# A change to a kernel

A Trainium2 kernel in raw Bass. Each change is traced through the code before it is run; then its result is given, and at the end why.

## The inputs

From the reference program:

~~~python
D_MODEL = 1024
BATCH = 1
SEQ = 512
DEPTH = 2
N_MIXERS = 4
RMS_EPS = 1e-6
LN_EPS = 1e-5
SSD_EXPAND = 2
SSD_D_INNER = SSD_EXPAND * D_MODEL
SSD_HEAD_DIM = 64
SSD_N_HEADS = SSD_D_INNER // SSD_HEAD_DIM
SSD_N_GROUPS = 8
SSD_HEADS_PER_GROUP = SSD_N_HEADS // SSD_N_GROUPS
SSD_D_STATE = 128
SSD_CONV = 4
SSD_CHUNK = 128
SSD_BC_DIM = SSD_N_GROUPS * SSD_D_STATE
SSD_CONV_DIM = SSD_D_INNER + 2 * SSD_BC_DIM
SSD_IN_DIM = SSD_D_INNER + SSD_CONV_DIM + SSD_N_HEADS
CONF_WIDTH = D_MODEL
CONF_KERNEL = 31
LRU_WIDTH = 1280
LRU_BLOCK = 256
LRU_N_BLOCKS = LRU_WIDTH // LRU_BLOCK
LRU_CONV = 4
LRU_C = 8.0
SGU_CHUNK = 128
SGU_FFN = 4 * D_MODEL
SGU_HALF = SGU_FFN // 2
SGU_GROUPS = 8
SGU_GROUP_DIM = SGU_HALF // SGU_GROUPS
FFN_HIDDEN = 2816
FFN_CONV = 3
_first_inputs = first_inputs
_narrow_inputs = first_inputs
DEPTH_2 = 1
MEM_LEN = 256
MLA_HEADS = 8
QK_NOPE = 64
QK_ROPE = 32
V_HEAD = 64
Q_LORA = 256
KV_LORA = 256
ROPE_THETA = 10000.0
Q_BLOCK = 128
S5_GROUP_CH = 16
def setup_inputs(seed=0):
    out = dict(first_inputs(seed))
    for name, value in second_inputs(seed + 1).items():
        if name != "x":
            out[name + "_2"] = value
    return out
def setup_inputs(seed=0):
    import zlib
    import numpy as np
    out = dict(_drawn_inputs(seed))
    spreads = {}
    factors = {}
    for name, (base, spread) in spreads.items():
        noise = np.random.default_rng([zlib.crc32(name.encode()), seed]).standard_normal(out[name].shape)
        drawn = base * np.exp(spread * noise) if base else spread * noise
        out[name] = __import__('jax').numpy.asarray(drawn.astype(out[name].dtype))
    for name, factor in factors.items():
        out[name] = (out[name] * factor).astype(out[name].dtype)
    return out
~~~

## The kernel

This version passes the check below. Parts that the changes do not touch are left out, as marked.

~~~python
from contextlib import ExitStack
import numpy as np
import concourse.bass as bass
from concourse import mybir
F32 = mybir.dt.float32
F32R = mybir.dt.float32r
BF16 = mybir.dt.bfloat16
I32 = mybir.dt.int32
ALU = mybir.AluOpType
ACT = mybir.ActivationFunctionType
AX = mybir.AxisListType
P = 128
T = 512
D = 1024
NK = D // P
TC = T // P
NSLOT = 2
NBANK = 4
SLOT = 8 * 512
PAD = 3
D_INNER, HEADS, CONV_DIM = 2048, 32, 4096
FFN, FFN_TILES = 2816, 22
CONF_TAPS = 31
# ... lines 24 to 30 left out
class Count:
    def __init__(self, start=0):
        self.s, self.dyn, self.per, self.s0 = start, 0, 0, 0
    @property
    def v(self):
        return self.s + self.dyn
    def inc(self, k=1):
        self.s += k
    def enter(self, i, per):
        self.s0, self.per, self.dyn = self.s, per, i * per
    def leave(self, n):
        assert self.s - self.s0 == self.per, (self.s - self.s0, self.per)
        self.s, self.dyn = self.s0 + n * self.per, 0
def at(ap, i):
    return ap[:, i, :] if isinstance(i, int) else ap[:, bass.ds(i, 1), :].squeeze(1)
def col(ap, i):
    return ap[:, i:i + 1] if isinstance(i, int) else ap[:, bass.ds(i, 1)]
# ... lines 48 to 80 left out
def build(nc, A, out):
    ctx = ExitStack()
    with ctx:
# ... lines 84 to 89 left out
        def sem(name):
            return ctx.enter_context(nc.semaphore(name))
# ... lines 92 to 101 left out
        par.add("dw_w", A["b_dw_w"][0].rearrange("k (n p) -> (k n) p", p=P))
        for name in ("dw_b", "ln_g", "ln_b", "pw2_b"):
            par.add(name, rows_of(A["b_" + name][0]))
        for name in ("q_norm_g", "kv_norm_g", "s5_d", "ln1_g", "ln1_b", "mem_ln_g", "mem_ln_b", "ln2_g", "ln2_b"):
            par.add(name, rows_of(A[name + "_2"][0]))
        for name in ("s5_a_re", "s5_a_im"):
            par.add(name, A[name + "_2"][0].rearrange("(n two) p -> n (two p)", two=2))
        NPB = par.blocks
        NPB_TILES = -(-NPB // 4)
        ident = sb("ident", [P, P])
        ones = sb("ones", [P, P])
        tri = sb("tri", [P, P])
        stri = sb("stri", [P, P])
        kc = sb("kc", [P, 4])
        pcol = sb("pcol", [P, NPB * P])
        hT = sb("hT", [P, NK, T])
        uT, uT_r = sb2("uT", [P, NK, T])
        sq, sq_r = sb2("sq", [P, NK, T])
        wring, wlo = zip(*[sb2(f"wring{r}", [P, SLOT]) for r in range(NSLOT)])
# ... lines 121 to 127 stand in the diff
            n = int(np.prod(shape))
            if dt == BF16:
                n = (n + 1) // 2
            a = top[0]
            top[0] += n
            assert top[0] <= ARENA, (top[0], ARENA)
            ap = arena[:, a:a + n]
            if dt != F32:
                ap = ap.bitcast(dt)
            if len(shape) == 2:
                ap = ap.rearrange("p (a b) -> p a b", b=shape[1])
            elif len(shape) == 3:
                ap = ap.rearrange("p (a b c) -> p a b c", b=shape[1], c=shape[2])
            return ap
        def carve_r(*shape):
            a = top[0]
            ap = carve(*shape)
            r = arena_r[:, a:top[0]]
            return ap, r if len(shape) == 1 else r.rearrange("p (a b) -> p a b", b=shape[1])
        def pcols(name, i, n=1):
            return cols(pcol, par.base[name] + i, n)
        def pc(name, i=0):
            return col(pcol, par.base[name] + i)
        tp = [ctx.enter_context(nc.psum_tensor(f"tp{i}", [P, T], F32)) for i in range(NBANK)]
        mp = [ctx.enter_context(nc.psum_tensor(f"mp{i}", [P, T], F32)) for i in range(4)]
        w_ready = [sem(f"w_ready{r}") for r in range(NSLOT)]
        tile_done = sem("tile_done")
        tile_evac = sem("tile_evac")
# ... lines 156 to 165 left out
        dve_chain = sem("dve_chain")
# ... lines 167 to 177 left out
        top[0] = 0
# ... lines 179 to 203 left out
        top[0] = ARENA - NSLOT * SLOT
        flat = lambda b: b[:].rearrange("p a b -> p (a b)")
        whi = [carve_r(SLOT) for _ in range(NSLOT)]
        wdhi = [(flat(uT), flat(uT_r)), (flat(sq), flat(sq_r))]
        u_lo, u_hi = (uT, uT_r), (sq, sq_r)
        h_lo = (hT, uT_r)
        top[0] = NBANK * T + 16 * T
        yhi = carve_r(16, T)
        top[0] = NBANK * T
        y_lo = carve_r(16, T)
        top[0] = NBANK * T
        ffa = carve(FFN_TILES, T)
        sgate = [carve(T) for _ in range(2)]
        ffhi = carve_r(FFN_TILES, T)
        top[0] = NBANK * T
        ff_lo = carve_r(FFN_TILES, T)
        top[0] = NBANK * T
        hg = carve(NK, T + CONF_TAPS - 1)
        glu_a = [carve(T) for _ in range(2)]
        glu_b = [carve(T) for _ in range(2)]
# ... lines 224 to 229 stand in the diff
        hq = carve(2, T)
        hkv = carve(2, T)
        us, us_r = carve_r(4, T)
        cosT = carve(T)
        sinT = carve(T)
        kro = carve(T)
        krr = carve(T)
        sc_consts = carve(4 + 64)
        second_top = top[0]
        posi = carve(T, dt=I32)
        ang = carve(T)
        turns = carve(T)
        wkr = carve(NK, 64)
        assert top[0] <= ARENA - NSLOT * SLOT
        top[0] = second_top
# ... lines 245 to 256 left out
        wuq = uT[:, 0:3, :].rearrange("p a b -> p (a b)").rearrange("p (k n) -> p k n", n=768)
        wrot = uT[:, 3, :].rearrange("p (k h n) -> p k h n", k=2, n=32)
        wukv = uT[:, 4:8, :].rearrange("p a b -> p (a b)").rearrange("p (k n) -> p k n", n=1024)
        S5T = 16
        top[0] = second_top
# ... lines 262 to 281 left out
        ct5 = [uT[:, k, :] for k in range(2)]
        st5 = [uT[:, 2 + k, :] for k in range(2)]
        pr5 = [uT[:, 4 + k, :] for k in range(4)]
        top[0] = ARENA - 4 * T
        us_hi, us_lo = carve_r(4, T), (us, us_r)
        top[0] = ARENA - NK * T
        gm_hi, gm_lo = carve_r(NK, T), (gm, gm_r)
        top[0] = NBANK * T
# ... lines 290 to 306 left out
        top[0] = 0
        wgu = (wring[0], wring[1], flat(uT), flat(sq))
# ... lines 309 to 342 left out
        top[0] = 0
# ... lines 344 to 349 left out
        top[0] = 0
# ... lines 351 to 379 left out
            "actturned",
            "actT",
            "down",
            "y0", "y1",
            "scattered",
        )}
        gathered = [sem(f"gathered{b}") for b in range(2)]
        fin_in = sem("fin_in")
        fin_ready = sem("fin_ready")
        var_ready, rs_ready = sem("var_ready"), sem("rs_ready")
        wait_taken = sem("wait_taken")
        moe_row = sem("moe_row")
        moe_again = sem("moe_again")
        block = ctx.enter_context(nc.Block())
        GPER = {"pe": 13, "act": 15, "dve": 20}
# ... lines 395 to 400 stand in the diff
        dend_ready = sem("dend_ready")
        def phase_end(eng, me, ph):
            ph.inc()
            eng.drain().then_inc(done[me], 1)
            for other in done:
                if other != me:
                    eng.wait_ge(done[other], ph.v)
        @block.sync
        def _(sp):
            tiles = Count()
            state = {"slots": 0, "last": 0}
            def slot(n_tiles, parts):
                r = state["slots"] % NSLOT
                if state["slots"] >= NSLOT:
                    sp.wait_ge(tile_done, tiles.v - state["last"])
                for dst, src in parts(wring[r]):
                    sp.dma_start(dst, src).then_inc(w_ready[r], 16)
                state["slots"] += 1
                state["last"] = n_tiles
                tiles.inc(n_tiles)
            def loop(n, slots_per, tiles_per, body):
                sp.wait_ge(tile_done, tiles.s - state["last"])
                state["last"] = tiles_per // slots_per
                s0 = state["slots"]
# ... lines 425 to 428 left out
                state["slots"] = s0 + n * slots_per
            def thirds(w, k, c0, n):
                def parts(ring):
# ... lines 432 to 435 left out
                    return [(dst[:, a:b, :], src[:, a:b, :]) for a, b in zip(cuts, cuts[1:])]
# ... lines 437 to 520 left out
            def quarter(w, k, c0, n):
                def parts(ring):
# ... lines 523 to 525 left out
                    return [(dst[:, :, a:b], src[:, :, a:b]) for a, b in zip(cuts, cuts[1:])]
# ... lines 527 to 538 left out
            for two in range(2):
                half = slice(64 * two, 64 * two + 64)
# ... lines 541 to 599 left out
            with sp.Else():
                sp.nop()
# ... lines 602 to 613 left out
        def _(pool):
            ph = Count()
            chain = Count()
            def link(ins):
                chain.inc()
                ins.then_inc(pool_chain, 1)
                pool.wait_ge(pool_chain, chain.v)
# ... lines 621 to 647 left out
            for n in range(2 * TC):
                before = TOK_TILES + 2 * n if n < TC else RES_TILES + 2 * (n - TC)
                pool.wait_ge(tile_evac, before + 2)
# ... lines 651 to 660 left out
            def m_gather(n, b, q):
                wait(moe["conv"], n + 1)
                wait(moe["turned"], n - 1)
                pool.nop().then_inc(wait_taken, 1)
                G.indirect_dma_start(out=xe[b], out_offset=None, in_=xtab,
                                     in_offset=bass.IndirectOffsetOnAxis(ap=sidx[q], axis=0)).then_inc(gathered[b], 16)
            def m_scatter(n, b, q):
# ... lines 668 to 670 left out
                pool.nop().then_inc(wait_taken, 1)
# ... lines 672 to 696 left out
            with pool.Else():
                pool.nop()
# ... lines 699 to 701 left out
        def _(pe):
            ph = Count()
            tiles = Count()
            slots = Count()
            nsq, nstat = Count(), Count()
            nw, nx = Count(), Count()
            def slot_wait():
                r = slots.s % NSLOT
                pe.wait_ge(w_ready[r], 48 * (slots.s // NSLOT + 1) + 48 // NSLOT * slots.dyn)
                slots.inc()
# ... lines 712 to 716 left out
            def tile(mms, lo=0, hi=P, n=T):
                b = tp[tiles.s % NBANK]
                if tiles.s >= NBANK:
                    pe.wait_ge(tile_evac, tiles.v - NBANK + 1)
# ... lines 721 to 724 left out
            def turn(srcs):
                b = tp[tiles.s % NBANK]
                if tiles.s >= NBANK:
                    pe.wait_ge(tile_evac, tiles.v - NBANK + 1)
                for k, src in enumerate(srcs):
                    m = src.shape[0]
                    n = src.shape[1]
                    ins = nc.tensor.transpose(b[0:n, k * P:k * P + m], src, ident[0:m, 0:m])
# ... lines 733 to 739 left out
            def proj_split(k, xhi, x, hi, order, fresh=False, each=None):
                r = slots.s % NSLOT
                slots.inc()
                n = len(order) * P
                parts = [b[:, 0:k * n].rearrange("p (k n) -> p k n", n=n) for b in (hi[r][1], wlo[r])]
                xparts = (xhi[1], x[1])
                for t, m in enumerate(order):
                    b = tp[tiles.s % NBANK]
                    pe.wait_ge(tile_evac, tiles.v - NBANK + 1)
                    for kk in range(k):
                        if t == 0 and kk in (0, -(-k // 2)):
                            pe.wait_ge(wlo_ready, nw.v + 1)
                            nw.inc()
                        if t == 0 and fresh:
                            pe.wait_ge(xlo_ready, nx.s + kk + 1)
                        for q, (wp, xp) in enumerate(((0, 0), (0, 1), (1, 0))):
                            ins = nc.tensor.matmul(b[:], parts[wp][:, kk, m * P:(m + 1) * P], xparts[xp][:, kk, :],
                                                   start=kk == 0 and q == 0, stop=kk == k - 1 and q == 2)
                    ins.then_inc(tile_done, 1)
                    tiles.inc()
                    if each is not None:
                        each(t)
            def proj_pairs(xs):
                w = slot_wait()[:, :].rearrange("p (k n) -> p k n", n=512)
                for m in (0, 2, 1, 3):
                    tile([(w[:, kk, m * P:(m + 1) * P], xs[:, kk, :]) for kk in range(NK)])
# ... lines 766 to 780 left out
            def ssd_group(g, b, feed):
# ... lines 782 to 784 left out
                for ct in range(2):
                    for c in range(TC):
                        ins = nc.tensor.transpose(mp[ct][:, c * P:(c + 1) * P], xg[b][:, ct, c * P:(c + 1) * P], ident[:])
                    ins.then_inc(core["pe"], 1)
                for c in range(TC):
                    ins = nc.tensor.transpose(mp[2][:, c * P:(c + 1) * P], bg[b][:, c * P:(c + 1) * P], ident[:])
                ins.then_inc(core["pe"], 1)
                for c in range(TC):
                    s = slice(c * P, (c + 1) * P)
# ... lines 794 to 809 left out
                for ct in range(2):
                    for c in range(TC):
                        s = slice(c * P, (c + 1) * P)
# ... lines 813 to 829 left out
            def project_group():
                w = slot_wait()[:, :].rearrange("p (k n) -> p k n", n=512)
                for m in range(4):
                    tile([(w[:, k, m * P:(m + 1) * P], uT[:, k, :]) for k in range(NK)])
            pe.wait_ge(misc_in, 16 * 5)
            for c in range(TC):
                for k in range(NK):
                    ins = nc.tensor.matmul(mp[0][:, c * HEADS:(c + 1) * HEADS], uT[:, k, c * P:(c + 1) * P], wdt[:, k, :],
# ... lines 838 to 850 left out
            pe.nop().then_inc(core["pe"], GPER["pe"])
            with pe.Fori(0, 3) as i:
                tiles.enter(i, 8)
                slots.enter(i, 2)
# ... lines 855 to 857 left out
            slots.leave(3)
# ... lines 859 to 861 left out
            for s in range(4):
                proj_split(NK, u_hi, u_lo, whi, range(4), fresh=s == 0, each=lambda m: y_square(4 * s + m - 2) if 4 * s + m >= 2 else None)
            nx.inc(NK)
# ... lines 865 to 868 left out
            for s in range(4):
                proj_split(16, yhi, y_lo, whi, range(2), fresh=s == 0)
            nx.inc(16)
            phase_end(pe, "pe", ph)
            def ffn():
                sum_squares(NK, sq, 0)
                phase_end(pe, "pe", ph)
                with pe.Fori(0, 5) as i:
                    tiles.enter(i, 8)
                    slots.enter(i, 2)
                    nw.enter(i, 4)
                    proj_split(NK, u_hi, u_lo, whi, (0, 2, 1, 3), fresh=True)
                    proj_split(NK, u_hi, u_lo, whi, (0, 2, 1, 3))
                tiles.leave(5)
                slots.leave(5)
                nw.leave(5)
                nx.inc(NK)
                proj_split(NK, u_hi, u_lo, whi, (0, 2, 1, 3))
                phase_end(pe, "pe", ph)
                with pe.Fori(0, 2) as i:
                    tiles.enter(i, 4)
                    slots.enter(i, 4)
                    nw.enter(i, 8)
                    for q in range(4):
                        proj_split(FFN_TILES, ffhi, ff_lo, wdhi, range(1), fresh=q == 0)
                tiles.leave(2)
                slots.leave(2)
                nw.leave(2)
                nx.inc(FFN_TILES)
                phase_end(pe, "pe", ph)
# ... lines 899 to 906 stand in the diff
            for s in range(2):
                proj_split(NK, u_hi, u_lo, whi, range(4), fresh=s == 0)
            nx.inc(NK)
            phase_end(pe, "pe", ph)
            ffn()
            sum_squares(NK, sq, 0)
            phase_end(pe, "pe", ph)
            proj_split(NK, u_hi, h_lo, whi, range(4), fresh=True)
            nx.inc(NK)
            pe.wait_ge(in2, 16 * 5)
            for half in range(2):
                tile([(wkr[:, k, 32 * half:32 * half + 32], hT[:, k, :]) for k in range(NK)], lo=64, hi=96)
            for s in range(5):
                proj_split(NK, u_hi, h_lo, whi, range(4))
            phase_end(pe, "pe", ph)
# ... lines 922 to 925 left out
            def head_proj(h):
# ... lines 927 to 930 left out
                pe.wait_ge(tile_evac, tiles.v - NBANK + 1)
# ... lines 932 to 937 left out
            def attention(s, n_items, per_head, blocks, q, k, v, o, probs, turned, before):
                for n in range(n_items + 3):
# ... lines 940 to 946 left out
                    if 0 <= m < n_items:
# ... lines 948 to 950 left out
                        for j in range(blocks(m)):
                            ins = nc.tensor.transpose(mp[2][:, j * P:(j + 1) * P], probs[m % 3][:, j * P:(j + 1) * P], ident[:])
# ... lines 953 to 986 left out
            for j in range(S5T + 1):
                if j < S5T:
                    q, r = j // 4, slice(32 * (j % 4), 32 * (j % 4) + 32)
                    for b in (btr, bti):
                        tile([(b[r, q, :], us[r, q, :])])
                if j >= 1:
                    m = j - 1
                    q, r = m // 4, slice(32 * (m % 4), 32 * (m % 4) + 32)
# ... lines 995 to 1000 left out
            for s in range(2):
                proj_split(4, us_hi, us_lo, wdhi, (4, 0, 5, 1, 6, 2, 7, 3), fresh=s == 0)
            nx.inc(4)
            phase_end(pe, "pe", ph)
            for s in range(2):
                proj_split(NK, gm_hi, gm_lo, wdhi, range(4), fresh=s == 0)
            nx.inc(NK)
# ... lines 1008 to 1033 left out
            layer_norm(NK, hT, uT)
# ... lines 1035 to 1044 left out
            proj_pairs(hT)
            pe.wait_ge(glu_ready, 2 + 2 * FFN_TILES + 8 + 8 + 2)
            proj(2, sact, 8)
            assert tiles.s == RES_TILES
# ... lines 1049 to 1072 left out
            def m_turn(n, b, g_value):
                pe.wait_ge(gathered[b], g_value)
                wait(moe["xT"], n)
                for k in range(NK):
                    ins = nc.tensor.transpose(tp[2 + k // 4][:, (k % 4) * P:(k % 4 + 1) * P], xe[b][:, k * P:(k + 1) * P], ident[:])
# ... lines 1078 to 1086 left out
            def m_actturn(n):
                wait(moe["act"], n + 1)
                wait(moe["actT"], n)
                for k in range(2):
                    ins = nc.tensor.transpose(mp[0][:, k * P:(k + 1) * P], actE[:, k * P:(k + 1) * P], ident[:])
# ... lines 1092 to 1135 left out
            with pe.Else():
                pe.nop()
# ... lines 1138 to 1140 left out
        def _(act):
            ph = Count()
            tiles = Count()
            nsq, nstat, nstd = Count(), Count(), Count()
            nconv, nsilu, nxc, nln, nglu = Count(), Count(), Count(), Count(), Count()
            chain = Count()
            def link(ins):
                chain.inc()
                ins.then_inc(act_chain, 1)
                act.wait_ge(act_chain, chain.v)
            def take(dst, func=ACT.Copy, bias=None, lo=0, hi=P, n=T, scale=1.0):
# ... lines 1152 to 1154 left out
                nc.scalar.activation(dst, b[lo:hi, 0:n], func, scale=scale, **kw).then_inc(tile_evac, 1)
                tiles.inc()
            def take_raw(func=ACT.Copy, bias=None):
# ... lines 1158 to 1161 left out
            slots = Count(8)
            def split_half(r, hi, a, b):
                nc.scalar.activation(hi[r][1][:, a:b], wring[r][:, a:b], ACT.Copy).then_inc(whi_ready, 1)
            def slot_in():
                r = slots.s % NSLOT
                act.wait_ge(w_ready[r], 48 * (slots.s // NSLOT + 1) + 48 // NSLOT * slots.dyn)
                slots.inc()
                return r
            def split_weight(hi, k, n):
                r = slot_in()
                for a, b in halves(k, n):
                    split_half(r, hi, a, b)
            def split_x(x, hi, ks):
                for kk in ks:
                    nc.scalar.activation(hi[1][:, kk, :], x[0][:, kk, :], ACT.Copy).then_inc(xhi_ready, 1)
            def split_both(hi, k, n, x, xhi):
                r = slot_in()
                half = -(-k // 2)
                for (a, b), ks in zip(halves(k, n), (range(half), range(half, k))):
                    split_half(r, hi, a, b)
                    split_x(x, xhi, ks)
# ... lines 1183 to 1186 left out
            def root(bank, width, eps, n=T):
                act.wait_ge(stat_ready, nstat.v + 1)
                nc.scalar.activation(std[:, 0:n], mp[bank][:, 0:n], ACT.Sqrt, scale=1.0 / width, bias=kc[:, eps:eps + 1])\
# ... lines 1190 to 1203 left out
            def ssd_rows(g, js):
                for j in js:
                    nc.scalar.activation(acsm[j % 2][0:HEADS, :], acsT[0:HEADS, :], ACT.Copy,
                                         scale=col(ident[0:HEADS, :], 4 * g + j)).then_inc(core["act"], 1)
            def ssd_group(g, b, feed):
# ... lines 1209 to 1211 left out
                for ct in range(2):
# ... lines 1213 to 1215 left out
                    nc.scalar.activation(dst, src, ACT.Copy).then_inc(core["act"], 1)
                act.wait_ge(core["pe"], pe0 + 3)
                nc.scalar.activation(btk, mp[2][:].rearrange("p (c n) -> p c n", n=P), ACT.Copy).then_inc(core["act"], 1)
# ... lines 1219 to 1245 left out
            def take_group(g, b, first=False):
                if not first:
# ... lines 1248 to 1256 left out
            act.nop().then_inc(core["act"], GPER["act"])
            act.nop().then_inc(silu_ready, NBANK)
            take_group(0, 0, first=True)
# ... lines 1260 to 1269 left out
            split_both(whi, NK, 512, u_lo, u_hi)
            for m in range(16 + 1):
                if m < 16:
                    take_raw(ACT.Silu)
                if m % 4 == 2:
                    split_weight(whi, *((NK, 512) if m < 12 else (16, 256)))
# ... lines 1276 to 1283 left out
            nc.scalar.activation(std[:], mp[0][:], ACT.Sqrt, scale=1.0 / D_INNER, bias=kc[:, 0:1]).then_inc(std_ready, 1)
            phase_end(act, "act", ph)
            split_x(y_lo, yhi, range(16))
            for m in range(NK):
                take_raw()
                if m % 2 == 0:
                    split_weight(whi, *((16, 256) if m < 6 else (NK, 512)))
            phase_end(act, "act", ph)
            def ffn():
# ... lines 1293 to 1295 left out
                def pair(p):
# ... lines 1297 to 1299 left out
                    act.wait_ge(glu_ready, nglu.v + 1)
                    nc.scalar.activation(sgate[p % 2][:], acc[(2 * p) % NBANK][:], ACT.Silu).then_inc(silu_ready, 1)
                    nglu.inc()
                    nsilu.inc()
                split_x(u_lo, u_hi, range(NK))
                with act.Fori(0, 5) as i:
                    tiles.enter(i, 8), nconv.enter(i, 8), nsilu.enter(i, 4), nglu.enter(i, 4), slots.enter(i, 2)
                    for p in range(4):
                        pair(p)
                        if p % 2 == 0:
                            split_weight(whi, NK, 512)
                tiles.leave(5), nconv.leave(5), nsilu.leave(5), nglu.leave(5), slots.leave(5)
                for p in range(2):
                    pair(p)
                phase_end(act, "act", ph)
                split_both(wdhi, FFN_TILES, P, ff_lo, ffhi)
                for m in range(NK):
                    if m + 1 < NK:
                        split_weight(wdhi, FFN_TILES, P)
                    take_raw()
                phase_end(act, "act", ph)
            ffn()
# ... lines 1322 to 1334 stand in the diff
            split_x(u_lo, u_hi, range(NK))
            for m in range(NK):
                take_raw(ACT.Identity, bias=pc("pw2_b", m))
                if m % 4 == 1:
                    split_weight(whi, NK, 512)
            phase_end(act, "act", ph)
            ffn()
            squares(NK, hT, sq)
            root(0, D, 0)
            phase_end(act, "act", ph)
            split_both(whi, NK, 512, h_lo, u_hi)
            for n, dst in enumerate((hq[:, 0, :], hq[:, 1, :], hkv[:, 0, :], hkv[:, 1, :])):
                take(dst)
                if n == 1:
                    split_weight(whi, NK, 512)
            take(kro[64:96, :], lo=64, hi=96)
            take(krr[64:96, :], lo=64, hi=96)
            for n in range(4 + 2 * NK):
# ... lines 1353 to 1356 left out
                if n % 4 == 1 and n < 16:
                    split_weight(whi, NK, 512)
# ... lines 1359 to 1368 left out
            def head_take(h):
# ... lines 1370 to 1378 left out
                nc.scalar.activation(kh[b][64:96, :], kro[64:96, :], ACT.Copy).then_inc(sin_ready, 1)
            def attention(s, n_items, blocks, scale, probs, turned, nmx, rsm, after):
                for n in range(n_items + 2):
                    if n < n_items:
                        act.wait_ge(s["masked"], n + 1)
                        p = probs[n % 3][:, 0:blocks(n) * P]
                        nc.scalar.activation(p, p, ACT.Exp, scale=scale, bias=nmx[:, n:n + 1],
# ... lines 1386 to 1388 left out
                    if m >= 0:
# ... lines 1390 to 1392 left out
                        nc.scalar.activation(turned[m % 2][:, 0:blocks(m) * P], mp[2][:, 0:blocks(m) * P], ACT.Copy)\
# ... lines 1394 to 1404 left out
            act.nop().then_inc(s5_a, 1)
# ... lines 1406 to 1414 left out
            take(ctn.rearrange("p a b -> p (a b)"), scale=-1.0)
            take(cti.rearrange("p a b -> p (a b)"), scale=-1.0)
            phase_end(act, "act", ph)
            for j in range(S5T):
                act.wait_ge(s5_ph, 2 * j + 1)
                nc.scalar.activation(st5[j % 2], st5[j % 2], ACT.Sin, scale=TWO_PI_DOWN).then_inc(sin_ready, 1)
                act.wait_ge(s5_ph, 2 * j + 2)
                nc.scalar.activation(ct5[j % 2], ct5[j % 2], ACT.Sin, scale=TWO_PI_DOWN).then_inc(sin_ready, 1)
# ... lines 1423 to 1431 left out
            slots.inc()
            split_both(wdhi, 4, 1024, us_lo, us_hi)
            for m in range(NK):
                act.wait_ge(glu_ready, nglu.v + 1)
                take(zr[m % 2], ACT.Sigmoid)
                take_raw()
                nglu.inc()
                if m % 4 == 1:
                    split_weight(wdhi, *((4, 1024) if m < 4 else (NK, 512)))
            phase_end(act, "act", ph)
            split_x(gm_lo, gm_hi, range(NK))
            for m in range(NK):
                take_raw()
                if m == 1:
                    split_weight(wdhi, NK, 512)
            phase_end(act, "act", ph)
            layer_norm(NK, xc, gs, hT, ACT.Identity, lambda kk: pc("ln1_b", kk))
# ... lines 1449 to 1452 left out
            layer_norm(NK, memc, memq, mT, ACT.Identity, lambda kk: pc("mem_ln_b", kk), n=256)
# ... lines 1454 to 1466 left out
            layer_norm(NK, xc, uT, hT, ACT.Identity, lambda kk: pc("ln2_b", kk))
# ... lines 1468 to 1477 left out
            for j in range(2):
                act.wait_ge(glu_ready, nglu.v + 1)
                take(ssil[j], ACT.Silu)
                take_raw()
                nglu.inc()
# ... lines 1483 to 1494 left out
            def m_xT(n, b):
                wait(moe["turned"], n + 1)
                wait(moe["gu"], n - 1)
                for half in range(2):
                    ins = nc.scalar.activation(xeT[b][:, 4 * half:4 * half + 4, :],
                                               tp[2 + half][:].rearrange("p (k n) -> p k n", n=P), ACT.Copy)
                ins.then_inc(moe["xT"], 1)
            def m_actT(n):
                wait(moe["actturned"], n + 1)
                wait(moe["down"], n)
                nc.scalar.activation(actET, mp[0][:, 0:256].rearrange("p (k n) -> p k n", n=P), ACT.Copy).then_inc(moe["actT"], 1)
            def m_y0(n, b):
                wait(moe["down"], n + 1)
                wait(moe["scattered"], 16 * n - 16)
                nc.scalar.activation(ye[b][:, 0:512], mp[2][:], ACT.Copy).then_inc(moe["y0"], 1)
# ... lines 1510 to 1534 left out
            with act.Else():
                act.nop()
# ... lines 1537 to 1542 left out
        def _(dve):
            ph = Count()
            chain = Count()
            tiles = Count()
            nconv, nsilu, nstat, nstd, nglu = Count(), Count(), Count(), Count(), Count()
            V = nc.vector
            def link(ins):
                chain.inc()
                ins.then_inc(dve_chain, 1)
                dve.wait_ge(dve_chain, chain.v)
            slots = Count(8)
            nw, nx = Count(), Count()
            def split_half(r, hi, a, b):
                dve.wait_ge(whi_ready, nw.v + 1)
                V.tensor_tensor(wlo[r][:, a:b], wring[r][:, a:b], hi[r][1][:, a:b].bitcast(F32), ALU.subtract).then_inc(wlo_ready, 1)
                nw.inc()
            def split_weight(hi, k, n):
                r = slots.s % NSLOT
                slots.inc()
                for a, b in halves(k, n):
                    split_half(r, hi, a, b)
            def split_x(x, hi, ks):
                for kk in ks:
                    dve.wait_ge(xhi_ready, nx.v + 1)
                    V.tensor_tensor(x[1][:, kk, :], x[0][:, kk, :], hi[1][:, kk, :].bitcast(F32), ALU.subtract).then_inc(xlo_ready, 1)
                    nx.inc()
            def split_both(hi, k, n, x, xhi):
                r = slots.s % NSLOT
                slots.inc()
                half = -(-k // 2)
                for (a, b), ks in zip(halves(k, n), (range(half), range(half, k))):
                    split_half(r, hi, a, b)
                    split_x(x, xhi, ks)
            def norm_scale(k, src, dst, gain, last=None, n=T):
# ... lines 1577 to 1579 left out
                for kk in range(k):
                    ins = V.scalar_tensor_tensor(dst[:, kk, :], src[:, kk, :], gain(kk), rinv[:, 0:n], ALU.mult, ALU.mult)
                    if last is not None:
                        ins.then_inc(last, 1)
            def layer_norm(k, src, centred, gain, n=T):
# ... lines 1585 to 1587 left out
                for kk in range(k):
                    V.tensor_tensor(centred[:, kk, :], src[:, kk, :], rinv[:, 0:n], ALU.subtract).then_inc(xc_ready, 1)
                nstat.inc()
                norm_scale(k, centred, centred, gain, last=ln_ready, n=n)
            def convolve(taps, w, bias, dst):
                r = raw[tiles.s % NBANK]
                dve.wait_ge(tile_evac, tiles.v + 1)
# ... lines 1595 to 1602 left out
            def residual(m, scale=None):
                r = raw[tiles.s % NBANK][:, PAD:PAD + T]
                dve.wait_ge(tile_evac, tiles.v + 1)
                h = at(hT, m)
                if scale is None:
                    ins = V.tensor_tensor(h, h, r, ALU.add)
                else:
                    ins = V.scalar_tensor_tensor(h, h, scale, r, ALU.mult, ALU.add)
# ... lines 1611 to 1613 left out
            def conv_group(g):
                for q in range(4):
                    c = 2 * g + q if q < 2 else (16 + g if q == 2 else 24 + g)
                    dve.wait_ge(silu_ready, nsilu.v + 1)
                    convolve(4, lambda t: pc("a_conv_w", 32 * t + c), pc("a_conv_b", c), acc[q][:])
                    nsilu.inc()
            def ssd_group(g, b, feed):
# ... lines 1621 to 1636 left out
                for j in range(4):
                    dve.wait_ge(core["act"], act0 + (6, 9, 12, 14)[j])
                    for c in range(TC):
                        s = slice(c * P, (c + 1) * P)
                        ins = V.tensor_scalar(sg[j][:, s], mp[j % 2][:, s], col(acs, c * HEADS + 4 * g + j), 0.0,
                                              ALU.subtract, ALU.min)
# ... lines 1643 to 1649 left out
                for c in (1, 2):
                    dve.wait_ge(core["dve"], (g + 1) * GPER["dve"] + 15 + c)
                    for j in range(4):
                        s = slice(64 * j, 64 * j + 64)
# ... lines 1654 to 1658 left out
                for ct in range(2):
                    dve.wait_ge(core["pe"], pe0 + 12 + ct)
                    V.scalar_tensor_tensor(at(yT, 2 * g + ct), xg[b][:, ct, :], col(dskc, 2 * g + ct), mp[ct][:],
# ... lines 1662 to 1664 left out
            dve.nop().then_inc(conv_ready, NBANK)
# ... lines 1666 to 1668 left out
            norm_scale(NK, hT, uT, lambda k: pc("norm_mix", k))
# ... lines 1670 to 1673 left out
            for c in range(TC):
                s = slice(c * HEADS, (c + 1) * HEADS)
# ... lines 1676 to 1683 left out
            for c in range(TC):
                s = slice(c * HEADS, (c + 1) * HEADS)
# ... lines 1686 to 1691 left out
            V.tensor_tensor(dend, mp[2][:, 0:P], acs, ALU.subtract).then_inc(dend_ready, 1)
# ... lines 1693 to 1695 left out
            dve.nop().then_inc(core["dve"], GPER["dve"])
            conv_group(0)
            with dve.Fori(0, 3) as i:
                tiles.enter(i, 8), nconv.enter(i, 8), nsilu.enter(i, 8)
                chain.enter(i, 24)
                ssd_group(2 * i, 0, lambda: conv_group(2 * i + 1))
                ssd_group(2 * i + 1, 1, lambda: conv_group(2 * i + 2))
            tiles.leave(3), nconv.leave(3), nsilu.leave(3), chain.leave(3)
# ... lines 1704 to 1706 left out
            split_both(whi, NK, 512, u_lo, u_hi)
            for m in range(16):
                if m % 4 == 2:
                    split_weight(whi, *((NK, 512) if m < 12 else (16, 256)))
                dve.wait_ge(tile_evac, tiles.v + 1)
# ... lines 1712 to 1716 left out
            norm_scale(16, yT, yT, lambda k: pc("a_norm", k))
            phase_end(dve, "dve", ph)
            split_x(y_lo, yhi, range(16))
            for m in range(NK):
                residual(m)
                if m % 2 == 0:
                    split_weight(whi, *((16, 256) if m < 6 else (NK, 512)))
            phase_end(dve, "dve", ph)
            def ffn(layer):
                nstat.inc()
                norm_scale(NK, hT, uT, lambda k: pc("norm_ffn", layer * NK + k))
                phase_end(dve, "dve", ph)
                def pair(p, b):
                    for half in range(2):
# ... lines 1731 to 1733 left out
                        convolve(3, lambda t: pc("f_conv_w", (layer * 3 + t) * 2 * FFN_TILES + c),
                                 pc("f_conv_b", layer * 2 * FFN_TILES + c), acc[(2 * b + half) % NBANK][:])
                    dve.wait_ge(silu_ready, NBANK + nsilu.v + 1)
                    nsilu.inc()
                    nglu.inc()
                    dve.wait_ge(conv_ready, NBANK + nconv.v)
                    V.tensor_tensor(at(ffa, p), sgate[b % 2][:], acc[(2 * b + 1) % NBANK][:], ALU.mult).then_inc(glu_ready, 1)
                split_x(u_lo, u_hi, range(NK))
                with dve.Fori(0, 5) as i:
                    tiles.enter(i, 8), nconv.enter(i, 8), nsilu.enter(i, 4), chain.enter(i, 16), nglu.enter(i, 4)
                    slots.enter(i, 2), nw.enter(i, 4)
                    for p in range(4):
                        pair(4 * i + p, p)
                        if p % 2 == 0:
                            split_weight(whi, NK, 512)
                tiles.leave(5), nconv.leave(5), nsilu.leave(5), chain.leave(5), nglu.leave(5), slots.leave(5), nw.leave(5)
                for p in range(2):
                    pair(20 + p, p)
                phase_end(dve, "dve", ph)
                split_both(wdhi, FFN_TILES, P, ff_lo, ffhi)
                for m in range(NK):
                    if m + 1 < NK:
                        split_weight(wdhi, FFN_TILES, P)
                    residual(m)
                phase_end(dve, "dve", ph)
            dve.nop().then_inc(glu_ready, 2)
            ffn(0)
            nstat.inc()
            norm_scale(NK, hT, uT, lambda k: pc("norm_mix", NK + k))
# ... lines 1763 to 1789 stand in the diff
            split_x(u_lo, u_hi, range(NK))
            for m in range(NK):
                residual(m)
                if m % 4 == 1:
                    split_weight(whi, NK, 512)
            phase_end(dve, "dve", ph)
            ffn(1)
            nstat.inc()
            norm_scale(NK, hT, hT, lambda k: pc("norm_final", k))
            phase_end(dve, "dve", ph)
            tiles.inc(4 + 2 + 20)
            def reduce_angle(r, a, n, shift):
                link(V.tensor_scalar(n, a, 1.0 / TWO_PI, shift, ALU.mult, ALU.add))
                link(V.tensor_scalar(n, n, ROUND, ROUND, ALU.add, ALU.subtract))
                link(V.scalar_tensor_tensor(r, n, -TWO_PI_HI, a, ALU.mult, ALU.add))
                link(V.scalar_tensor_tensor(r, n, -TWO_PI_LO, r, ALU.mult, ALU.add))
                if shift:
                    link(V.tensor_scalar(r, r, shift * TWO_PI, None, ALU.add))
                return V.tensor_scalar(r, r, PI_BELOW, -PI_BELOW, ALU.min, ALU.max)
            rot = slice(64, 96)
            split_both(whi, NK, 512, h_lo, u_hi)
# ... lines 1811 to 1813 left out
            for _ in range(5):
                split_weight(whi, NK, 512)
            phase_end(dve, "dve", ph)
            nstat.inc()
            norm_scale(2, hq, hq, lambda k: pc("q_norm_g", k))
# ... lines 1819 to 1827 left out
            norm_scale(2, hkv, hkv, lambda k: pc("kv_norm_g", k))
# ... lines 1829 to 1837 left out
            def attention(s, n_items, per_head, blocks, causal, scale, probs, mx, nmx, rsm, rrc, out_tile, after):
                for n in range(n_items + 1):
                    if n < n_items:
# ... lines 1841 to 1853 left out
                        V.tensor_scalar(nmx[:, n:n + 1], mx[:, n:n + 1], -scale, None, ALU.mult).then_inc(s["masked"], 1)
# ... lines 1855 to 1872 left out
            for m in range(NK):
                r = raw[tiles.s % NBANK][:, PAD:PAD + T]
                dve.wait_ge(tile_evac, tiles.v + 1)
# ... lines 1876 to 1880 left out
            are, aim = pcols("s5_a_re", 0, S5T), pcols("s5_a_im", 0, S5T)
# ... lines 1882 to 1902 left out
            link(V.tensor_tensor(S(11), S(11), S(12), ALU.subtract))
# ... lines 1904 to 1907 left out
            for dst, a, b, op in ((bda, bre, bim, ALU.subtract), (bdb, bim, bre, ALU.add)):
                link(V.tensor_tensor(btmp, b, wide(11), ALU.mult))
                link(V.tensor_tensor(y5.rearrange("p (a b) -> p a b", b=32)[:, :, 0:16], a, wide(10), ALU.mult))
                for two in range(2):
                    half = slice(64 * two, 64 * two + 64)
# ... lines 1913 to 1921 left out
            def phases(j):
                dsts = ((st5[j % 2], 0.0), (ct5[j % 2], 0.25))
                for n, (dst, shift) in enumerate(dsts):
                    ins = V.tensor_scalar(wtb[n], iot, S(5)[:, j:j + 1], shift, ALU.mult, ALU.add)
                yield ins
                for n, (dst, shift) in enumerate(dsts):
                    ins = V.tensor_scalar(dst, wtb[n], ROUND, ROUND, ALU.add, ALU.subtract)
                yield ins
                for n, (dst, shift) in enumerate(dsts):
                    ins = V.tensor_tensor(dst, wtb[n], dst, ALU.subtract).then_inc(s5_ph, 1)
# ... lines 1932 to 1936 left out
            for j in range(S5T):
# ... lines 1938 to 1941 left out
                dve.wait_ge(tile_evac, tiles.v + 2)
# ... lines 1943 to 1949 left out
                ins = V.tensor_tensor(zr[1], zr[1], t5, ALU.subtract)
# ... lines 1951 to 1966 left out
            for q in range(4):
                V.scalar_tensor_tensor(us[:, q, :], us[:, q, :], pc("s5_d", q), mp[q][:], ALU.mult, ALU.add).then_inc(s5_cat, 1)
            phase_end(dve, "dve", ph)
            slots.inc()
            split_both(wdhi, 4, 1024, us_lo, us_hi)
            for m in range(NK):
                dve.wait_ge(tile_evac, tiles.v + 2)
# ... lines 1974 to 1977 left out
                nglu.inc()
                b = zr[m % 2]
                link(V.tensor_tensor(b, b, r, ALU.mult))
                dve.nop().then_inc(conv_ready, 1)
                link(V.tensor_tensor(b, b, gs[:, m, :], ALU.mult))
                V.tensor_tensor(gm[:, m, :], gm[:, m, :], b, ALU.add).then_inc(glu_ready, 1)
                if m % 4 == 1:
                    split_weight(wdhi, *((4, 1024) if m < 4 else (NK, 512)))
            phase_end(dve, "dve", ph)
            split_x(gm_lo, gm_hi, range(NK))
            for m in range(NK):
                residual(m, ALPHA)
                if m == 1:
                    split_weight(wdhi, NK, 512)
            phase_end(dve, "dve", ph)
            layer_norm(NK, hT, xc, lambda k: pc("ln1_g", k))
# ... lines 1994 to 2045 left out
            for j in range(2):
                dve.wait_ge(tile_evac, tiles.v + 2)
# ... lines 2048 to 2053 left out
                dve.nop().then_inc(conv_ready, 1)
                dve.nop().then_inc(glu_ready, 1)
            for m in range(NK):
                dve.wait_ge(tile_evac, tiles.v + 1)
# ... lines 2058 to 2123 left out
            with dve.If(crowded > CAP):
                with dve.Fori(0, 3) as bb:
                    V.tensor_scalar(slotrow, slotrow, float(CAP), None, ALU.add).then_inc(moe_row, 1)
                    dve.wait_ge(moe_row, bb + 1)
                    dve.nop().then_inc(wait_taken, 1)
# ... lines 2129 to 2165 left out
~~~

## The check

Each version is built for the chip and then run in the instruction-level simulator with its race detector on. The run must end, and the outputs must be finite and agree with the reference within bounds. A version can fail by a data race, a semaphore race, a deadlock, NaN or inf, wrong values, a read of memory that it has not written, or a refusal by the build. The simulator fills memory that was never written with NaN and refuses most reads of bytes that still belong to an earlier tile.

## Change 1, to the kernel above

~~~diff
--- before.py
+++ after.py
@@ -121,7 +121,7 @@
         raw = [sb(f"raw{r}", [P, PAD + T]) for r in range(NBANK)]
         std = sb("std", [P, T])
         rinv = sb("rinv", [P, T])
-        ARENA = 27900
+        ARENA = 28080
         arena, arena_r = sb2("arena", [P, ARENA])
         top = [0]
         def carve(*shape, dt=F32, at_=None):
@@ -224,6 +224,17 @@
         cv = carve(NK, T)
         xc = sq
         lnsq = carve(NK, T)
+        HGW = T + CONF_TAPS - 1
+        cvb = [carve(T) for _ in range(2)]
+        hghi = [carve_r(HGW) for _ in range(2)]
+        top[0] -= 2 * HGW + 2 * T + NK * T
+        DIAGS = 10
+        dghi, dglo = [list(d) for d in zip(*[(carve_r(P), carve_r(P)) for _ in range(DIAGS)])]
+        hglo = [carve_r(HGW) for _ in range(2)]
+        tapc_hi = carve_r(CONF_TAPS * NK)
+        tapc_lo = carve(CONF_TAPS * NK)
+        assert top[0] <= ARENA - NSLOT * SLOT
+        PE_TAPS = [11] * (NK - 1) + [16]
         top[0] = NBANK * T
         gm, gm_r = carve_r(NK, T)
         gs = carve(NK, T)
@@ -395,6 +406,9 @@
         core = {e: sem(f"ssd_core_{e}") for e in GPER}
         ysq_used = sem("ysq_used")
         glu_ready = sem("glu_ready")
+        hghi_ready, hglo_ready = sem("hghi_ready"), sem("hglo_ready")
+        tapc_ready, diag_ready, tap_used = sem("tapc_ready"), sem("diag_ready"), sem("tap_used")
+        conv_taken = sem("conv_taken")
         negabs_ready = sem("negabs_ready")
         softplus_ready = sem("softplus_ready")
         dA_ready = sem("dA_ready")
@@ -899,8 +913,31 @@
             ffn()
             sum_squares(NK, sq, 0)
             phase_end(pe, "pe", ph)
+            taps_done = Count()
+            def conv_taps(j):
+                pe.wait_ge(hglo_ready, j + 1)
+                if j >= 2:
+                    pe.wait_ge(conv_taken, j - 1)
+                for n in range(PE_TAPS[j]):
+                    back = CONF_TAPS - 1 - n
+                    d = taps_done.s % DIAGS
+                    pe.wait_ge(diag_ready, 2 * taps_done.s + 2)
+                    shift = slice(CONF_TAPS - 1 - back, CONF_TAPS - 1 - back + T)
+                    xh, xl = hghi[j % 2][1][:, shift], hglo[j % 2][1][:, shift]
+                    first, last = n == 0, n == PE_TAPS[j] - 1
+                    nc.tensor.matmul(mp[2 + j % 2][:], dghi[d][1], xh, start=first, stop=False)
+                    nc.tensor.matmul(mp[2 + j % 2][:], dghi[d][1], xl, start=False, stop=False)
+                    ins = nc.tensor.matmul(mp[2 + j % 2][:], dglo[d][1], xh, start=False, stop=last)
+                    ins.then_inc(tap_used, 1)
+                    taps_done.inc()
+            def conv_between(s, t):
+                j = 2 * s + t // 2 - 1
+                if t % 2 == 1 and j >= 0:
+                    conv_taps(j)
             for s in range(4):
-                proj_pairs(uT)
+                proj_split(NK, u_hi, u_lo, whi, (0, 2, 1, 3), fresh=s == 0, each=lambda t: conv_between(s, t))
+            nx.inc(NK)
+            conv_taps(NK - 1)
             phase_end(pe, "pe", ph)
             layer_norm(NK, cv, lnsq)
             phase_end(pe, "pe", ph)
@@ -1322,13 +1359,31 @@
             squares(NK, hT, sq)
             root(0, D, 0)
             phase_end(act, "act", ph)
+            split_both(whi, NK, 512, u_lo, u_hi)
+            nc.scalar.activation(tapc_hi[1], pcols("dw_w", 0, CONF_TAPS * NK), ACT.Copy).then_inc(tapc_ready, 1)
+            split_weight(whi, NK, 512)
+            act.wait_ge(tapc_ready, 2)
+            tap = 0
             for j in range(NK):
                 act.wait_ge(glu_ready, nglu.v + 1)
                 take(glu_a[j % 2][:], ACT.Identity, bias=pc("pw1_b", j))
                 take(glu_b[j % 2][:], ACT.Sigmoid, bias=pc("pw1_b", NK + j))
                 nglu.inc()
-            phase_end(act, "act", ph)
-            slots.inc(4)
+                act.wait_ge(glu_ready, nglu.v + 2)
+                if j >= 2:
+                    act.wait_ge(tap_used, sum(PE_TAPS[:j - 1]))
+                nc.scalar.activation(hghi[j % 2][1], hg[:, j, :], ACT.Copy).then_inc(hghi_ready, 1)
+                if j in (1, 3):
+                    split_weight(whi, NK, 512)
+                for n in range(PE_TAPS[j]):
+                    if tap >= DIAGS:
+                        act.wait_ge(tap_used, tap - DIAGS + 1)
+                    c = n * NK + j
+                    nc.scalar.activation(dghi[tap % DIAGS][1], ident[:], ACT.Copy,
+                                         scale=col(tapc_hi[1].bitcast(F32), c)).then_inc(diag_ready, 1)
+                    nc.scalar.activation(dglo[tap % DIAGS][1], ident[:], ACT.Copy, scale=col(tapc_lo, c)).then_inc(diag_ready, 1)
+                    tap += 1
+            phase_end(act, "act", ph)
             split_weight(whi, NK, 512)
             layer_norm(NK, xc, lnsq, uT, ACT.Silu, lambda kk: pc("ln_b", kk))
             phase_end(act, "act", ph)
@@ -1763,27 +1818,45 @@
             for k in range(NK):
                 V.memset(hg[:, k, 0:CONF_TAPS - 1], 0.0)
             phase_end(dve, "dve", ph)
-            for j0 in range(0, NK, 2):
-                pair = (j0, j0 + 1)
-                for j in pair:
-                    dve.wait_ge(tile_evac, tiles.v + 2)
-                    tiles.inc(2)
-                    V.tensor_tensor(hg[:, j, CONF_TAPS - 1:], glu_a[j % 2][:], glu_b[j % 2][:], ALU.mult).then_inc(glu_ready, 1)
-                    nglu.inc()
+            split_both(whi, NK, 512, u_lo, u_hi)
+            dve.wait_ge(tapc_ready, 1)
+            V.tensor_tensor(tapc_lo, pcols("dw_w", 0, CONF_TAPS * NK), tapc_hi[1].bitcast(F32), ALU.subtract).then_inc(tapc_ready, 1)
+            split_weight(whi, NK, 512)
+            def add_taps(j):
+                dve.wait_ge(tap_used, sum(PE_TAPS[:j + 1]))
+                link(V.tensor_tensor(cv[:, j, :], cv[:, j, :], cvb[j % 2], ALU.add))
+                V.tensor_tensor(cv[:, j, :], cv[:, j, :], mp[2 + j % 2][:], ALU.add).then_inc(conv_taken, 1)
+            for j in range(NK):
+                dve.wait_ge(tile_evac, tiles.v + 2)
+                tiles.inc(2)
+                V.tensor_tensor(hg[:, j, CONF_TAPS - 1:], glu_a[j % 2][:], glu_b[j % 2][:], ALU.mult).then_inc(glu_ready, 1)
+                nglu.inc()
                 dve.wait_ge(glu_ready, 2 + nglu.v)
-                for t in range(CONF_TAPS):
-                    for j in pair:
-                        x = hg[:, j, CONF_TAPS - 1 - t:CONF_TAPS - 1 - t + T]
-                        w = pc("dw_w", (CONF_TAPS - 1 - t) * NK + j)
-                        if t == 0:
-                            ins = V.tensor_scalar(cv[:, j, :], x, w, pc("dw_b", j), ALU.mult, ALU.add)
-                        else:
-                            dve.wait_ge(dve_chain, chain.v - 1)
-                            ins = V.scalar_tensor_tensor(cv[:, j, :], x, w, cv[:, j, :], ALU.mult, ALU.add)
-                        ins.then_inc(dve_chain, 1)
-                        chain.inc()
-            phase_end(dve, "dve", ph)
-            slots.inc(4)
+                for t in range(CONF_TAPS - PE_TAPS[j]):
+                    part = cv[:, j, :] if t % 2 == 0 else cvb[j % 2]
+                    x = hg[:, j, CONF_TAPS - 1 - t:CONF_TAPS - 1 - t + T]
+                    w = pc("dw_w", (CONF_TAPS - 1 - t) * NK + j)
+                    if t >= 2:
+                        dve.wait_ge(dve_chain, chain.v - 1)
+                        ins = V.scalar_tensor_tensor(part, x, w, part, ALU.mult, ALU.add)
+                    elif t == 0:
+                        ins = V.tensor_scalar(part, x, w, pc("dw_b", j), ALU.mult, ALU.add)
+                    else:
+                        ins = V.tensor_scalar(part, x, w, None, ALU.mult)
+                    ins.then_inc(dve_chain, 1)
+                    chain.inc()
+                    if t == 3:
+                        dve.wait_ge(hghi_ready, j + 1)
+                        if j >= 2:
+                            dve.wait_ge(tap_used, sum(PE_TAPS[:j - 1]))
+                        V.tensor_tensor(hglo[j % 2][1], hg[:, j, :], hghi[j % 2][1].bitcast(F32), ALU.subtract).then_inc(hglo_ready, 1)
+                    if t == 5 and j >= 1:
+                        add_taps(j - 1)
+                if j in (1, 3):
+                    split_weight(whi, NK, 512)
+            dve.wait_ge(dve_chain, chain.v)
+            add_taps(NK - 1)
+            phase_end(dve, "dve", ph)
             split_weight(whi, NK, 512)
             layer_norm(NK, cv, xc, lambda k: pc("ln_g", k))
             phase_end(dve, "dve", ph)
~~~

### Trace

1. Hunks in order.
   - ARENA goes from 27900 to 28080 words.
   - New carvings: cvb, hghi, a step back of `top`, ten dghi/dglo pairs, hglo, tapc_hi, tapc_lo, PE_TAPS.
   - Six new semaphores.
   - PE: pw1 moves from `proj_pairs` to `proj_split` with whi. `conv_taps` accumulates in mp[2] and mp[3].
   - ACT: splits weights and x, and writes tapc_hi, hghi and the diagonals. `slots.inc(4)` goes.
   - DVE: splits, tapc_lo, a per-j tap loop on two partial sums (cv, cvb), hglo, and `add_taps`. `slots.inc(4)` goes.

2. Arena addresses in words. `hg` starts at 2048 and takes 8*542 = 4336, to 6384. glu_a and glu_b end at 8432, cv at 12528, lnsq at 16624, cvb at 17648, hghi at 18732. The step back is 1084+1024+4096 = 6204, giving 12528. The diagonals take 2560, to 15088; hglo ends at 16172, tapc_hi at 16420, tapc_lo at 16668. whi starts at 28080-8192 = 19888, above everything here.

3. But tapc_lo ends at 16668 and cvb[0] starts at 16624. Do 44 words collide? They are tapc_lo columns 204 to 247. ACT reads column `c = n * NK + j`, at most 15*8+7 = 127, so no overwritten column is ever read. The write/write pair remains: DVE writes tapc_lo, then cvb[0] at j=0, t=1. Between them `.then_inc(tapc_ready, 1)` feeds `act.wait_ge(tapc_ready, 2)`, the ACT takes follow it, and DVE waits on their tile_evac. The overlap is real but ordered and harmless.

4. SBUF total. Printed words: ident to stri 512, kc 4, hT/uT/sq 12288, wring 8192, raw 2060, std and rinv 1024, arena 28080, in all 52160 words or 208640 bytes, plus pcol. Visible parameter rows suggest about eight blocks, 1024 words, hence 212736 of roughly 212992 bytes. It is tight. NPB and any further tensor stand in omitted lines, so the total cannot be closed; a ninth block would exceed the limit. The growth is 720 bytes. This stays a residual risk.

5. Tap coverage. PE tap n uses shift start 30-(30-n) = n and weight row n. DVE tap t uses start 30-t and row 30-t, for t below 31-PE_TAPS. With 11, DVE covers rows 30 down to 11 and PE 10 down to 0. With 16 (j=7), DVE covers 30 to 16 and PE 15 to 0. Every row is used once; the bias enters at t=0 only. The PE slice ends at 15+512 = 527, within 542.

6. Slots. ACT and DVE each split four: `split_both`, `split_weight`, and those at j=1 and 3, replacing `slots.inc(4)`. PE's four `proj_split` calls use four. Wlo increments are eight against eight waits. `nx.inc(NK)` matches eight xlo increments. Weight order (0,2,1,3) and n=512 match the old layout. May the third split overwrite whi[r] while PE reads it? `slot_in` waits on w_ready, and the DMA follows `sp.wait_ge(tile_done, ...)` for the slot two back. PE is through with it by then. uT becomes its low part in place and sq its high part; sq's earlier readers precede a phase_end, and xc = sq is written after the next.

7. First trips. PE does tiles 0 to 3 on banks freed earlier, then `conv_taps(0)`. ACT takes tiles 0 and 1. Its second wait, `nglu.v + 2` after the increment, equals base 2 plus j+1 products, so hg row j is complete. It writes hghi[0] and diagonals 0 to 9, and tap 10 waits tap_used 1. DVE gives hglo at t=3 without needing PE, so PE starts and frees the ring. No cycle at j=0.

8. j=1: ACT takes tiles 2 and 3, writes hghi[1], then splits slot 2, which needs tile_done of tiles 0 to 3, finished before conv_taps(0). Its last diagonal, tap 21, needs tap_used 12, the first tap of conv_taps(1). PE reaches that after tiles 4 and 5, which need tile_evac 1 and 2. DVE add_taps(0) needs tap_used 11, whose diagonals are already made.

9. Middle, j=3: ACT takes tiles 6 and 7, issued before conv_taps(2). Slot 3 needs tiles 4 to 7 done. PE tiles 8 and 9 need tile_evac 5 and 6, provided at ACT j=2. conv_taps(3) needs conv_taken 2, from add_taps(1) at DVE j=2, t=5, which needs tap_used 22. It advances. PE's fourth slot needs DVE's split at the end of j=3, whose add_taps(2) needs 33 taps, all before that slot.

10. Last, j=7: conv_taps(7) needs conv_taken 6, from add_taps(5) during j=6. Sixteen diagonals flow through ten places as PE consumes them. The final `add_taps` waits for 77+16 = 93. Both t=3 and t=5 occur among 15 DVE taps.

11. Buffer reuse. A diagonal is rewritten at tap_used ≥ tap-9, counted by the third matmul; the Trainium skill's TensorE page says matmuls complete in program order, so the first two are read out too. hghi[j%2] waits for the taps of j-2, and PE's `hglo_ready` wait before those carries DVE's read of hghi. hglo has the same tap_used wait.

12. PSUM. DVE reads mp[2+j%2] only after that group's taps finish, while PE may write the other bank. Return to the bank needs conv_taken: conv_taps(j) waits j-1, i.e. add_taps(j-2). `start` is only on the first matmul, and interleaved projections use tp banks, so no accumulating group's bits are cleared.

13. DVE chain. At t≥2 the wait `chain.v - 1` covers t-2, the writer of the same partial. At t=5 of row j, row j-1's last cv and cvb writes are long covered. `link` orders the first add before the second. The last row has an explicit full chain wait. cvb reuse follows the link in add_taps(j-2).

14. Operands. The r views are written by ACT or DVE before matmul, and tensor_tensor takes one PSUM input at most. ACT Copy with a [P,1] scale also appears in ssd_rows. Odd word offsets of the moving operand are element-aligned, which the Trainium skill's SBUF page requires. tapc_hi is covered by tapc_ready 2; that semaphore's two increments are ordered by DVE's wait for 1.

15. Weighing. No race, cycle or uncovered read appears. The riskiest new access is PE rewriting mp[2+j%2], closed by `pe.wait_ge(conv_taken, j - 1)`. The remaining doubt is the near-full SBUF, with a build refusal the likeliest failure. The forecast is a pass.

Verdict before the run: it passes the check (chance of passing: 85 in 100).

### Result

The version passed the check. It also gave the right result on a Trainium2 chip.

## Why change 1 passed

A near version failed with a data race:

~~~text
PsumBankConflict: PSUM bank conflict (core 0): DVE READ(mp2) and the earlier PE WRITE(mp2) both use PSUM bank 6, partitions 0-31, and nothing orders them: the earlier instruction is PE instruction #3263 and engine DVE is only synchronized with PE instructions through #3233.
Prior Instruction I-3573 :  PE Matmult out=[dt.float32@mp2_set:[[512, 128], [1, 512]]] in=[dt.float32r@arena_r_set+17658:[[28080, 128], [1, 512]], dt.float32r@arena_r_set+12656:[[28080, 128], [1, 128]]] start_tensor_calc=False stop_tensor_calc=True tile_size=(128, 128) tile_position=(0, 0)  update:S[tap_used]++1
[cut]
~~~

From that version to this one:

~~~diff
--- before.py
+++ after.py
@@ -409,5 +409,5 @@
         hghi_ready, hglo_ready = sem("hghi_ready"), sem("hglo_ready")
         tapc_ready, diag_ready, tap_used = sem("tapc_ready"), sem("diag_ready"), sem("tap_used")
-        conv_done, conv_taken = sem("conv_done"), sem("conv_taken")
+        conv_taken = sem("conv_taken")
         negabs_ready = sem("negabs_ready")
         softplus_ready = sem("softplus_ready")
@@ -931,5 +931,4 @@
                     ins.then_inc(tap_used, 1)
                     taps_done.inc()
-                pe.nop().then_inc(conv_done, 1)
             def conv_between(s, t):
                 j = 2 * s + t // 2 - 1
@@ -1373,5 +1372,5 @@
                 act.wait_ge(glu_ready, nglu.v + 2)
                 if j >= 2:
-                    act.wait_ge(conv_done, j - 1)
+                    act.wait_ge(tap_used, sum(PE_TAPS[:j - 1]))
                 nc.scalar.activation(hghi[j % 2][1], hg[:, j, :], ACT.Copy).then_inc(hghi_ready, 1)
                 if j in (1, 3):
@@ -1825,5 +1824,5 @@
             split_weight(whi, NK, 512)
             def add_taps(j):
-                dve.wait_ge(conv_done, j + 1)
+                dve.wait_ge(tap_used, sum(PE_TAPS[:j + 1]))
                 link(V.tensor_tensor(cv[:, j, :], cv[:, j, :], cvb[j % 2], ALU.add))
                 V.tensor_tensor(cv[:, j, :], cv[:, j, :], mp[2 + j % 2][:], ALU.add).then_inc(conv_taken, 1)
@@ -1850,5 +1849,5 @@
                         dve.wait_ge(hghi_ready, j + 1)
                         if j >= 2:
-                            dve.wait_ge(conv_done, j - 1)
+                            dve.wait_ge(tap_used, sum(PE_TAPS[:j - 1]))
                         V.tensor_tensor(hglo[j % 2][1], hg[:, j, :], hghi[j % 2][1].bitcast(F32), ALU.subtract).then_inc(hglo_ready, 1)
                     if t == 5 and j >= 1:
~~~

The easiest place to break is DVE's read of `mp[2 + j % 2][:]` in `add_taps`. `dve.wait_ge(tap_used, sum(PE_TAPS[:j + 1]))` keeps it right, because the tap's third matmul itself carries `ins.then_inc(tap_used, 1)`.

The near version waited on `conv_done`, raised by `pe.nop().then_inc(conv_done, 1)`. The Trainium skill's PSUM page gives the rule: a nop is a sequencer instruction, and its increment can fire while an earlier matmul is still in flight.

The message fits `conv_taps(0)`. The moving operand at 17658 is `hghi[0]` (17648) plus shift 10, and the stationary operand at 12656 is `dglo[0]`. Tap 10 uses that diagonal, and 11 is row 0's whole count. The colliding read is then likely that of `add_taps(0)`. DVE was ordered only through #3233, 30 instructions before #3263, as many as the matmuls of taps 1 to 10. That probably reflects ACT's `tap_used` wait of 1, passed on through `tile_evac`.

ACT's `hghi` and DVE's `hglo` rewrites also waited on `conv_done` and now wait on `tap_used`. The message does not name them. The near version on a chip: not run.

The trace in hindsight. Steps 11 and 12 decided it: the third matmul does the counting, matmuls complete in order, and DVE reads only after the group's taps finish. Step 12 did not quote the `tap_used` wait in `add_taps`; steps 8 and 10 gave its values, 11 and 93. Step 15 put the greatest risk on `conv_taken`, the opposite direction of the same bank handover.

The recounts hold: 16668 against 16624 gives 44 shared words, the highest column read is 127, and 77+16 = 93.

Step 4 rested on a guessed eight blocks and left-out lines. The result settles that the whole fits, not the block count.

To carry over. To be checked when matmul results are handed to another engine: that the awaited semaphore is raised by the last matmul itself, by a later matmul or by a drain, or by an instruction whose engine had already waited for one of these, and not by a nop behind it with no wait or drain between, and that the count covers every matmul of the group.
